# A change to a kernel

A Trainium2 kernel in Tile for eight cores. Each change is traced through the code before it is run; then its result is given, and at the end why.

## The inputs

From the reference program:

~~~python
D_MODEL = 1024
BATCH = 1
SEQ = 256
DEPTH = 1
DEC_BATCH = 1
DEC_SEQ = 1024
PAST_LEN = 128
SSD_D_INNER = 1024
SSD_HEAD_DIM = 64
SSD_N_HEADS = SSD_D_INNER // SSD_HEAD_DIM
SSD_N_GROUPS = 2
SSD_D_STATE = 64
SSD_CONV = 5
SSD_CHUNK = 128
SSD_CONV_DIM = SSD_D_INNER + 2 * SSD_N_GROUPS * SSD_D_STATE
ATTN_HEADS = 8
ATTN_HEAD_DIM = 64
ATTN_V_DIM = 2 * ATTN_HEAD_DIM
ATTN_QK_WIDTH = ATTN_HEADS * 2 * ATTN_HEAD_DIM
ATTN_V_WIDTH = ATTN_HEADS * ATTN_V_DIM
Q_BLOCK = 128
REL_BUCKETS = 32
REL_MAX_DIST = 128
PEER_N_KEYS = 128
PEER_N_EXPERTS = PEER_N_KEYS * PEER_N_KEYS
PEER_HEADS = 8
PEER_D_KEY = 128
PEER_TOPK = 16
PEER_TOKEN_BLOCK = 128
IN_WIDTH = SSD_D_INNER + SSD_CONV_DIM + 2 * SSD_N_HEADS + 2 * ATTN_QK_WIDTH + ATTN_V_WIDTH + 2 * D_MODEL
EPS = 1e-6
kernel_name = "hybrid_ssd_diffattn_peer_encoder"
~~~

## The kernel

This version passes the check below. Parts that the changes do not touch are left out, as marked.

~~~python
import numpy as np
import ml_dtypes
import concourse.bass as bass
import concourse.tile as tile
from concourse import mybir
BF = mybir.dt.bfloat16
F32 = mybir.dt.float32
U32 = mybir.dt.uint32
AL = mybir.AluOpType
AF = mybir.ActivationFunctionType
AX = mybir.AxisListType
ALL8 = [list(range(8))]
ALLAX = ("core_a", "core_b", "hbm")
DBG = None
EPS = 1e-6
def input_shard_spec():
    return {
        "rel_bias": (None, ALLAX),
        "dt_bias_f": (None, ALLAX),
        "dt_bias_b": (None, ALLAX),
        "a_log_f": (None, ALLAX),
        "a_log_b": (None, ALLAX),
        "d_skip": (None, ALLAX),
        "peer_u": (None, ALLAX, None),
        "peer_v": (None, ALLAX, None),
    }
def _consts():
    i = np.arange(128)
    r, c = i[:, None], i[None, :]
    parts = {}
    parts["ident"] = (r == c)
    parts["incf"] = (r <= c)
    parts["incb"] = (r >= c)
    parts["stf"] = (r > c)
    parts["stb"] = (r < c)
    parts["blk"] = ((r // 64) == (c // 64)) / 64.0
    parts["o128"] = np.full((128, 128), 1 / 128.0)
    parts["o512"] = np.full((128, 128), 1 / 512.0)
    parts["o1024"] = np.full((128, 128), 1 / 1024.0)
    parts["ones"] = np.ones((128, 128))
    parts["iota"] = np.broadcast_to(c, (128, 128))
    parts["iota16"] = np.broadcast_to(np.tile(np.arange(16), 16)[None, :], (128, 256))
    parts["hmask"] = ((r // 16) == (np.arange(128)[None, :] // 16))
    parts["tsel"] = ((r % 16) == np.arange(16)[None, :])
    off, o, arrs = {}, 0, []
    for k, a in parts.items():
        a = np.asarray(a, np.float32)
        off[k] = (o, a.shape[1])
        o += a.shape[1]
        arrs.append(a)
    return np.concatenate(arrs, 1).astype(ml_dtypes.bfloat16), off
def _buckets():
    x = np.arange(2048) - 1023
    n = np.abs(x)
    starts = [12, 16, 23, 32, 46, 64, 91]
    b = np.where(n < 8, n, 8 + sum((n >= s).astype(int) for s in starts))
    b = b + np.where(x > 0, 16, 0)
    return (np.arange(32)[:, None] == b[None, :]).astype(ml_dtypes.bfloat16)
def _flags():
    p = np.arange(128)[:, None]
    owner = np.concatenate([np.broadcast_to(np.arange(8)[None], (128, 8)), 4 * np.arange(2)[None] + p // 32], 1)
    return (np.arange(8)[:, None, None] == owner[None]).astype(np.float32)
def kernel(tc, ins, outs):
    nc = tc.nc
    V, S, P, G, Y = nc.vector, nc.scalar, nc.tensor, nc.gpsimd, nc.sync
    pid = nc.partition_id()
    pid = pid if not hasattr(pid, "snap") else pid
    cnp, coff = _consts()
    cdram = nc.inline_tensor(cnp, name="consts")
    bdram = nc.inline_tensor(_buckets(), name="buckets")
    fdram = nc.inline_tensor(_flags(), name="flags")
    const = tc.alloc_tile_pool(name="const", bufs=1)
    psum = tc.alloc_tile_pool(name="psum", bufs=4, space=bass.MemoryType.PSUM)
    dram = tc.alloc_tile_pool(name="dram", bufs=1, space=bass.MemoryType.DRAM)
    def ps(shape, dt=F32, tag="mm", bufs=4):
        return psum.tile(shape, dt, tag=tag, bufs=bufs, name=tag)
    def dump(name, ap, shape, dt):
        if DBG is not None:
            d = DBG(name, shape, dt)
            Y.dma_start(d[tuple(slice(None) for _ in shape)], ap)
    ct = const.tile([128, cnp.shape[1]], BF, name="ct")
    Y.dma_start(ct[:], cdram[:, :])
    def C(k, n=None):
        o, w = coff[k]
        return ct[:, o:o + (n or w)]
    ident = C("ident")
    flags = const.tile([128, 10], F32, name="flags")
    Y.dma_start(flags[:], fdram[bass.ds(pid, 1), :, :].rearrange("o p t -> p (o t)"))
    def col(name, ap_dram, n, dt=BF):
        t = const.tile([128, n], dt, name=name)
        Y.dma_start(t[:], ap_dram)
        return t
# ... lines 93 to 95 left out
    def tofloat(name, t, n):
        f = const.tile([128, n], F32, name=name)
        V.tensor_copy(f[:], t[:])
        return f
# ... lines 100 to 102 left out
    epst = const.tile([128, 1], F32, name="epst")
    V.memset(epst[:], EPS)
    def rsq(out, src):
        S.activation(out, src, AF.Ln, bias=epst[:])
        S.activation(out, out, AF.Exp, scale=-0.5)
    def half2(name, d):
        t = const.tile([128, 1], BF, name=name + "b")
        for m in range(2):
            Y.dma_start(t[m * 64:(m + 1) * 64, :], d[0, :].rearrange("(p o) -> p o", o=1))
        return tofloat(name, t, 1)
# ... lines 113 to 117 left out
    par = const.tile([128, 12], BF, name="par")
    for j, nme in enumerate(["dt_bias_f", "dt_bias_b", "a_log_f", "a_log_b"]):
        Y.dma_start(par[:, 2 * j:2 * j + 2], ins[nme][0:1, :].partition_broadcast(128) if False else ins[nme][0:1, :].broadcast_to([128, 2]))
    parf = const.tile([128, 8], F32, name="parf")
    V.tensor_copy(parf[:], par[:, 0:8])
    aneg = const.tile([128, 4], F32, name="aneg")
    S.activation(aneg[:], parf[:, 4:8], AF.Exp)
    V.tensor_scalar(aneg[:], aneg[:], -1.0, None, op0=AL.mult)
    dsk = const.tile([128, 1], BF, name="dsk")
# ... lines 127 to 129 left out
    cw = const.tile([128, 15], BF, name="cw")
    cb = const.tile([128, 3], BF, name="cb")
    grp = pid // 4
    cvw = ins["conv_w"][0, :, 0, :]
    cvb = ins["conv_b"][0, :]
    def lin(ap):
        return ap.rearrange("(p o) -> p o", o=1)
    with nc.allow_non_contiguous_dma("small params"):
# ... lines 138 to 146 left out
    lamt = const.tile([128, 4, 64], BF, name="lamt")
    for j, nme in enumerate(["lambda_q1", "lambda_k1", "lambda_q2", "lambda_k2"]):
        Y.dma_start(lamt[:, j, :], ins[nme][0:1, :].broadcast_to([128, 64]))
    lprod = const.tile([128, 2, 64], F32, name="lprod")
    lamf = const.tile([128, 2], F32, name="lamf")
    for j in range(2):
        V.tensor_tensor(lprod[:, j, :], lamt[:, 2 * j, :], lamt[:, 2 * j + 1, :], op=AL.mult)
    V.tensor_reduce(lamf[:], lprod[:], axis=AX.X, op=AL.add)
    S.activation(lamf[:], lamf[:], AF.Exp)
    nlam = const.tile([128, 1], F32, name="nlam")
    V.tensor_tensor(nlam[:], lamf[:, 1:2], lamf[:, 0:1], op=AL.subtract)
    V.tensor_scalar(nlam[:], nlam[:], -0.2, None, op0=AL.add)
    wk = tc.alloc_tile_pool(name="wk", bufs=2)
    ph1 = tc.alloc_tile_pool(name="ph1", bufs=1)
    uTp = tc.alloc_tile_pool(name="uTp", bufs=1, side="right")
    uT = uTp.tile([128, 8, 2048], BF, name="uT")
    ph1a = tc.alloc_tile_pool(name="ph1a", bufs=1, side="right")
    st1 = ph1a
    w_in = ins["w_in"][0]
    wz = ph1a.tile([128, 8, 128], BF, name="wz")
    wx = ph1a.tile([128, 8, 128], BF, name="wx")
    wB = ph1a.tile([128, 8, 128], BF, name="wB")
    wC = ph1a.tile([128, 8, 128], BF, name="wC")
    wq = ph1a.tile([128, 8, 128], BF, name="wq")
    wkk = ph1a.tile([128, 8, 128], BF, name="wkk")
    wv = ph1a.tile([128, 8, 132], BF, name="wv")
    def wsl(o, n):
        return w_in[:, bass.ds(o, n)].rearrange("(k p) c -> p k c", p=128)
    xnT = ph1a.tile([128, 8, 1280], BF, name="xnT")
    def norm_tile(src, n):
        xt = st1.tile([128, 1024], BF, tag="xt", name="xt", bufs=3)
        Y.dma_start(xt[:n, :], src)
        sq = st1.tile([128, 1024], BF, tag="sq", name="sq", bufs=2)
        ss = st1.tile([128, 1], F32, tag="ss", name="ss", bufs=3)
        S.activation(sq[:n, :], xt[:n, :], AF.Square, accum_out=ss[:n, :])
        rs = st1.tile([128, 1], F32, tag="rs", name="rs", bufs=3)
        S.activation(rs[:n, :], ss[:n, :], AF.Ln, bias=epst[:n, :], scale=1.0 / 1024)
        S.activation(rs[:n, :], rs[:n, :], AF.Exp, scale=-0.5)
        xs = st1.tile([128, 1024], BF, tag="xs", name="xs", bufs=3)
        V.tensor_scalar(xs[:n, :], xt[:n, :], rs[:n, :], None, op0=AL.mult)
        return xt, xs
    def transp(src, n):
        pt = ps([128, 8, 128], BF)
        for k in range(8):
            P.transpose(pt[:, k, :n], src[:n, k * 128:(k + 1) * 128], ident[:n, :n])
        return pt
    xp, xsam = ins["x_prompt"][0], ins["x_sample"][0]
    for i in range(10):
        src = xp[i * 128:(i + 1) * 128, :] if i < 2 else xsam[(i - 2) * 128:(i - 1) * 128, :]
        _, xs = norm_tile(src, 128)
        pt = transp(xs, 128)
# ... lines 198 to 212 left out
    xoT = const.tile([128, 8, 160], BF, name="xoT")
    xnoT = const.tile([128, 8, 160], BF, name="xnoT")
    for o, n, src in ((0, 128, xsam[bass.ds(pid * 128, 128), :]), (128, 32, xp[bass.ds(pid * 32, 32), :])):
        xt, xs = norm_tile(src, n)
        pt = transp(xt, n)
        S.copy(xoT[:, :, o:o + n], pt[:, :, :n])
        pt = transp(xs, n)
# ... lines 220 to 222 left out
    bo = ph1a.tile([32, 2048], BF, name="bo")
    Y.dma_start(bo[:], bdram[:, :])
    tb = ph1.tile([32, 1], BF, name="tb")
    Y.dma_start(tb[:], ins["rel_bias"][:, 0:1])
    b1 = ph1a.tile([128, 2048], BF, name="b1")
# ... lines 228 to 231 left out
    bd = dram.tile([129 * 2048], BF, name="bd")
    Y.dma_start(bd[0:128 * 2048].rearrange("(p l) -> p l", l=2048), b1[:])
    Bm = ph1.tile([128, 1920], BF, name="Bm")
    Y.dma_start(Bm[:], bd[127:127 + 128 * 2047].rearrange("(p l) -> p l", l=2047)[:, 0:1920])
    dump("Bm", Bm[:], [128, 1920], BF)
    CH = [(0, 256), (256, 512), (768, 512)]
    PADO = lambda t: t + 2 if t < 256 else t + 6
    cdiag = ph1a.tile([128, 15, 128], BF, name="cdiag")
# ... lines 240 to 242 left out
    for j, w in enumerate((wx, wB, wC)):
        raw = ph1a.tile([128, 1288], BF, name="raw%d" % j)
        for a, b in ((0, 2), (258, 262), (1286, 1288)):
            V.memset(raw[:, a:b], 0.0)
        for t0, n in CH:
# ... lines 248 to 252 left out
        cv = ph1.tile([128, 1280], BF, name="cv%d" % j)
        for t0, n in CH:
# ... lines 255 to 261 left out
    zs = ph1.tile([128, 1280], BF, name="zs")
    for t0, n in CH:
# ... lines 264 to 268 left out
    for j, (w, gn) in enumerate(((wq, qg), (wkk, kg))):
        t = ph1.tile([128, 1280], BF, name="qk%d" % j)
        for t0, n in CH:
# ... lines 272 to 274 left out
            sq = wk.tile([128, 512], BF, tag="sqk", name="sqk")
# ... lines 276 to 278 left out
            rs = wk.tile([128, 512], F32, tag="rsk", name="rsk", bufs=1)
# ... lines 280 to 283 left out
    vt = ph1.tile([128, 10, 128], BF, name="vt")
    dtr = ph1.tile([128, 10, 4], F32, name="dtr")
# ... lines 286 to 291 left out
    dts = ph1.tile([128, 10, 4], F32, name="dts")
    S.activation(dts[:], dtr[:], AF.Softplus)
    av = ph1.tile([128, 10, 4], BF, name="av")
    af = ph1.tile([128, 10, 4], F32, name="af")
# ... lines 296 to 307 left out
    projp = tc.alloc_tile_pool(name="proj", bufs=1, side="right")
    ssdp = tc.alloc_tile_pool(name="ssd", bufs=1, side="right")
    send1 = projp.tile([128, 8, 2, 160], BF, name="send1")
    rec1 = projp.tile([128, 8, 2, 160], BF, name="rec1")
    def send_view(which, i):
        if i >= 2:
            return send1[:, i - 2, which, 0:128]
        return send1[:, 4 * i:4 * i + 4, which, 128:160]
    def as_out(ap, i):
        return ap if i >= 2 else ap.rearrange("p (g t) -> p g t", g=4)
    pd = ps([128, 40])
    P.matmul(pd[:, 0:20], C("stf"), av[:, :, 0:2], start=True, stop=True)
    P.matmul(pd[:, 20:40], C("stb"), av[:, :, 2:4], start=True, stop=True)
    wst = ph1.tile([128, 10, 4], F32, name="wst")
    ed = ph1.tile([128, 2, 10, 2], F32, name="ed")
# ... lines 323 to 328 left out
    dec = ph1.tile([128, 10, 2], F32, name="dec")
    S.activation(dec[:], pd2[:].rearrange("p (c h) -> p c h", c=10), AF.Exp)
    Mt = ssdp.tile([128, 10, 4, 128], BF, name="Mt")
    Cp = ssdp.tile([128, 10, 2, 128], BF, name="Cp")
    Xd = ssdp.tile([128, 10, 4, 64], BF, name="Xd")
    stt = ssdp.tile([128, 10, 2, 64], F32, name="stt")
    msk = ct[:, coff["incf"][0]:coff["incf"][0] + 256].rearrange("p (d l) -> p d l", d=2)
    for c in range(10):
        cs = slice(c * 128, (c + 1) * 128)
        pt = ps([128, 2, 128], BF)
        P.transpose(pt[:, 0, :], xc[:, cs], ident)
        P.transpose(pt[:, 1, :], Bc[:, cs], ident)
        XB = wk.tile([128, 2, 128], BF, tag="XB", name="XB")
# ... lines 342 to 344 left out
        cbm = wk.tile([128, 2, 128], BF, tag="cbm", name="cbm")
        V.tensor_tensor(cbm[:], pcb[:].unsqueeze(1).to_broadcast([128, 2, 128]), msk, op=AL.mult)
        pseg = ps([128, 4, 128])
        for q in range(4):
            lm = wk.tile([128, 128], BF, tag="lm", name="lm", bufs=4)
            V.tensor_scalar(lm[:], C("stf" if q < 2 else "stb"), af[:, c, q:q + 1], None, op0=AL.mult)
            P.matmul(pseg[:, q, :], lm[:], C("incf" if q < 2 else "incb"), start=True, stop=True)
        E = wk.tile([128, 4, 128], BF, tag="E", name="E")
# ... lines 353 to 355 left out
        X = XB[:, 0, :].rearrange("p (h q) -> p h q", h=2).unsqueeze(1).to_broadcast([128, 2, 2, 64])
        V.tensor_tensor(Xd[:, c].rearrange("p (d h) q -> p d h q", d=2), X,
                        dts[:, c].rearrange("p (d h) -> p d h", d=2).unsqueeze(3).to_broadcast([128, 2, 2, 64]), op=AL.mult)
        Xw = wk.tile([128, 4, 64], BF, tag="Xw", name="Xw")
# ... lines 360 to 371 left out
        Ee = wk.tile([128, 2, 128], BF, tag="Ee", name="Ee")
        S.activation(Ee[:], pe[:], AF.Exp)
        V.tensor_tensor(Cp[:, c], Ee[:], Cc[:, cs].unsqueeze(1).to_broadcast([128, 2, 128]), op=AL.mult)
    prev = ssdp.tile([128, 10, 2, 64], F32, name="prev")
    prevb = ssdp.tile([128, 10, 2, 64], BF, name="prevb")
    for d, lo in ((0, 0), (1, 64)):
        hp = slice(lo, lo + 64)
        for c0, c1 in ((0, 2), (2, 10)):
# ... lines 380 to 386 left out
    for c in range(10):
        cs = slice(c * 128, (c + 1) * 128)
        py = ps([128, 128])
# ... lines 390 to 394 left out
        ysum = wk.tile([128, 128], F32, tag="ysum", name="ysum")
        V.scalar_tensor_tensor(ysum[:], xc[:, cs], dskf[:], py[:], op0=AL.mult, op1=AL.add)
        V.tensor_tensor(send_view(0, c), as_out(ysum[:], c), as_out(zs[:, cs], c), op=AL.mult)
    for i in range(10):
# ... lines 399 to 402 left out
        for m in range(2):
            mp = slice(m * 64, m * 64 + 64)
            p = ps([128, 1024], tag="big", bufs=2)
# ... lines 406 to 408 left out
            sf = wk.tile([128, 1024], F32, tag="sf", name="sf")
            mx = wk.tile([128, 1], F32, tag="mx", name="mx", bufs=4)
# ... lines 411 to 413 left out
            pt_ = wk.tile([128, 1024], BF, tag="P%d" % m, name="Pm")
            sm = wk.tile([128, 1], F32, tag="sm", name="sm", bufs=4)
            S.activation(pt_[:, :n_k], sf[:, :n_k], AF.Exp, bias=mx[:], accum_out=sm[:])
            r = wk.tile([128, 1], F32, tag="r", name="r", bufs=4)
            V.reciprocal(r[:], sm[:])
            d_ = wk.tile([128, 128], BF, tag="dg%d" % m, name="dg")
# ... lines 420 to 425 left out
        wT = wk.tile([128, 8, 128], BF, tag="wT", name="wT")
# ... lines 427 to 437 left out
        sq = wk.tile([128, 128], BF, tag="sqo", name="sqo")
        S.activation(sq[:], po[:], AF.Square)
        p2 = ps([128, 128])
        P.matmul(p2[:], C("o128"), sq[:], start=True, stop=True)
        rs = wk.tile([128, 128], F32, tag="rso", name="rso")
        rsq(rs[:], p2[:])
        V.scalar_tensor_tensor(send_view(1, i), as_out(po[:], i), slg[:], as_out(rs[:], i), op0=AL.mult, op1=AL.mult)
    dump("send1", send1[:], [128, 8, 2, 160], BF)
    u = ins["peer_u"][0]
    for e in range(16):
        ut = wk.tile([128, 1024], BF, tag="ut", name="ut")
        Y.dma_start(ut[:], u[e * 128:(e + 1) * 128, :])
        pt = transp(ut, 128)
        (V.tensor_copy if e % 2 else S.copy)(uT[:, :, e * 128:(e + 1) * 128], pt[:])
    th = projp.tile([128, 16, 160], BF, name="th")
    for j in range(8):
        wg = projp.tile([128, 8, 256], BF, tag="wg", name="wg", bufs=2)
# ... lines 455 to 459 left out
        S.activation(th[:, 2 * j:2 * j + 2, :], p[:], AF.Tanh, scale=0.5)
    pw = []
    for nme in ("w_ssd_proj", "w_attn_proj", "w_out", "peer_w_q"):
        if len(pw) == 3:
            break
        t = projp.tile([128, 8, 1024], BF, tag="pw", name="pw", bufs=3)
        if True:
            Y.dma_start(t[:], ins[nme][0].rearrange("(k p) c -> p k c", p=128))
        pw.append(t)
    ws, wa, wo = pw[:3]
    skn = projp.tile([128, 2, 64], BF, name="skn")
    Y.dma_start(skn[:], ins["peer_sub_keys"][0].rearrange("m k d -> k m d"))
    pt = ps([128, 128], BF)
    P.transpose(pt[:], skn[:].rearrange("p m d -> p (m d)"), ident)
    skT = projp.tile([128, 128], BF, name="skT")
    S.copy(skT[:], pt[:])
    ssdp.release()
    from concourse.kernels.custom_comms.mesh import tile_mesh_alltoall_device, tile_mesh_allgather_device
    tile_mesh_alltoall_device(tc, rec1[:].rearrange("p s w t -> p s (w t)"), send1[:].rearrange("p s w t -> p s (w t)"),
                              replica_groups=ALL8)
    ph1.release()
    wk.release()
    big = tc.alloc_tile_pool(name="big", bufs=1)
    pc = tc.alloc_tile_pool(name="pc", bufs=1)
    wk = tc.alloc_tile_pool(name="wkB", bufs=2)
    yn = pc.tile([128, 8, 160], BF, name="yn")
    rsg = pc.tile([128, 2, 160], F32, name="rsg")
    sqy = pc.tile([128, 8, 160], BF, name="sqy")
# ... lines 488 to 495 left out
    mix = pc.tile([128, 8, 160], BF, name="mix")
    for j in range(0, 8, 2):
        p1 = ps([128, 2, 160])
        p2 = ps([128, 2, 160])
# ... lines 500 to 505 left out
        m1 = wk.tile([128, 2, 160], F32, tag="m1", name="m1")
        m2 = wk.tile([128, 2, 160], F32, tag="m2", name="m2")
# ... lines 508 to 510 left out
    hT = pc.tile([128, 8, 160], F32, name="hT")
    sqh = pc.tile([128, 8, 160], BF, name="sqh")
    for j in range(0, 8, 2):
        p1 = ps([128, 2, 160])
# ... lines 515 to 523 left out
    rsh = pc.tile([128, 160], F32, name="rsh")
    rsq(rsh[:], ph[:])
    x2T = big.tile([128, 8, 160], BF, name="x2T")
    for j in range(8):
        V.scalar_tensor_tensor(x2T[:, j, :], hT[:, j, :], g2f[:, j:j + 1], rsh[:], op0=AL.mult, op1=AL.mult)
    hb = pc.tile([128, 8, 160], BF, name="hb")
    S.copy(hb[:], hT[:])
    dump("hT", hT[:], [128, 8, 160], F32)
    dump("x2T", x2T[:], [128, 8, 160], BF)
    x2a = big.tile([128, 8, 8, 160], BF, name="x2a")
    tile_mesh_allgather_device(tc, x2a[:].rearrange("p r k t -> p r (k t)"), x2T[:].rearrange("p k t -> p (k t)"),
                               "R p f -> S p R f", replica_groups=ALL8)
    hbp = pc.tile([128, 8, 128], BF, name="hbp")
    S.copy(hbp[:].rearrange("p k (g t) -> p k g t", g=4), hT[:, :, 128:160].unsqueeze(2).to_broadcast([128, 8, 4, 32]))
    htok = big.tile([128, 2, 1024], BF, name="htok")
    for w in range(2):
        for hf in range(2):
            p = ps([128, 512])
            for k in range(4):
                kk = hf * 4 + k
                l = hb[:, kk, 0:128] if w == 0 else hbp[:, kk, :]
                P.matmul(p[:, k * 128:(k + 1) * 128], l, ident, start=True, stop=True)
            S.copy(htok[:, w, hf * 512:(hf + 1) * 512], p[:])
    wpq = projp.tile([128, 8, 1024], BF, tag="pw", name="pw", bufs=3)
    Y.dma_start(wpq[:], ins["peer_w_q"][0].rearrange("(k p) c -> p k c", p=128))
    pq = pc.tile([128, 10, 8, 16], BF, name="pq")
    for j in range(0, 8, 2):
        p1 = ps([128, 2, 160])
        for jj in range(2):
            cs = slice((j + jj) * 128, (j + jj + 1) * 128)
            for k in range(8):
                P.matmul(p1[:, jj, :], wpq[:, k, cs], x2T[:, k, :], start=(k == 0), stop=(k == 7))
        S.copy(pq[:, :, j:j + 2, :].rearrange("p i h t -> p h i t"), p1[:].rearrange("p h (i t) -> p h i t", i=10))
    top = pc.tile([128, 10, 2, 16], F32, name="top")
    tix = pc.tile([128, 10, 2, 16], U32, name="tix")
    best = pc.tile([128, 10, 16], F32, name="best")
    pos = pc.tile([128, 10, 16], U32, name="pos")
    def top16(vals, idxs, src, scratch):
        V.max(vals[:, 0:8], src)
        V.max_index(idxs[:, 0:8], vals[:, 0:8], src)
        V.match_replace(scratch, vals[:, 0:8], src, -3e38)
        V.max(vals[:, 8:16], scratch)
        V.max_index(idxs[:, 8:16], vals[:, 8:16], scratch)
    for i in range(10):
        if i % 4 == 0:
            ni = min(4, 10 - i)
            sc = pc.tile([128, 2, 4, 128], F32, tag="sc", name="sc", bufs=3)
            for m in range(2):
                mp = slice(m * 64, m * 64 + 64)
                p = ps([128, 4, 128])
                for q in range(ni):
                    P.matmul(p[:, q, :], pq[mp, i + q].rearrange("p h t -> p (h t)"), skT[mp, :], start=True, stop=True)
                S.copy(sc[:, m, :ni, :], p[:, :ni, :])
        for m in range(2):
            scr = wk.tile([128, 128], F32, tag="scr", name="scr")
            top16(top[:, i, m], tix[:, i, m], sc[:, m, i % 4, :], scr[:])
        cand = wk.tile([128, 16, 16], F32, tag="cand", name="cand")
        V.tensor_tensor(cand[:], top[:, i, 0, :].unsqueeze(2).to_broadcast([128, 16, 16]),
                        top[:, i, 1, :].unsqueeze(1).to_broadcast([128, 16, 16]), op=AL.add)
        scr2 = wk.tile([128, 256], F32, tag="scr2", name="scr2")
        top16(best[:, i], pos[:, i], cand[:].rearrange("p a b -> p (a b)"), scr2[:])
    gate = pc.tile([128, 10, 16], F32, name="gate")
    gsum = pc.tile([128, 10], F32, name="gsum")
    V.tensor_tensor(gate[:], best[:], best[:, :, 0:1].to_broadcast([128, 10, 16]), op=AL.subtract)
    S.activation(gate[:], gate[:], AF.Exp)
    V.tensor_reduce(gsum[:], gate[:], axis=AX.X, op=AL.add)
    V.reciprocal(gsum[:], gsum[:])
    V.tensor_tensor(gate[:], gate[:], gsum[:].unsqueeze(2).to_broadcast([128, 10, 16]), op=AL.mult)
    ab = pc.tile([128, 2, 10, 16], U32, name="ab")
    V.tensor_scalar(ab[:, 0], pos[:], 4, None, op0=AL.logical_shift_right)
    V.tensor_scalar(ab[:, 1], pos[:], 15, None, op0=AL.bitwise_and)
    abf = pc.tile([128, 2, 10, 16], BF, name="abf")
    V.tensor_copy(abf[:], ab[:])
    tixf = pc.tile([128, 10, 2, 16], BF, name="tixf")
    V.tensor_copy(tixf[:], tix[:])
    vals = pc.tile([128, 3, 10, 16], BF, name="vals")
    V.tensor_copy(vals[:, 2], gate[:])
    i16 = C("iota16").rearrange("p (a b) -> p a b", a=16)
    for i in range(10):
        for m in range(2):
            eq = wk.tile([128, 16, 16], BF, tag="eq", name="eq")
            V.tensor_tensor(eq[:], abf[:, m, i, :].unsqueeze(2).to_broadcast([128, 16, 16]), i16, op=AL.is_equal)
            V.tensor_tensor(eq[:], eq[:], tixf[:, i, m, :].unsqueeze(1).to_broadcast([128, 16, 16]), op=AL.mult)
            with nc.allow_low_precision("one nonzero term"):
                V.tensor_reduce(vals[:, m, i, :], eq[:], axis=AX.X, op=AL.add)
    hm = C("hmask").rearrange("p (h j) -> p h j", h=8)
    tkc = big.tile([128, 3, 160], F32, name="tkc")
    pk = ps([128, 3, 160])
    for i in range(10):
        for w in range(3):
            ex = wk.tile([128, 8, 16], BF, tag="ex", name="ex", bufs=4)
            V.tensor_tensor(ex[:], vals[:, w, i, :].unsqueeze(1).to_broadcast([128, 8, 16]), hm, op=AL.mult)
            P.matmul(pk[:, w, i * 16:(i + 1) * 16], ex[:].rearrange("p h j -> p (h j)"), C("tsel"), start=True, stop=True)
    V.tensor_copy(tkc[:], pk[:])
    dump("tkc", tkc[:], [128, 3, 160], F32)
    wk.release()
    pc.release()
    projp.release()
    p2b = tc.alloc_tile_pool(name="p2b", bufs=1)
    p2a = tc.alloc_tile_pool(name="p2a", bufs=1, side="right")
    wk = p2a
    Gr = p2a.tile([128, 5, 8, 16, 32], BF, name="Gr")
    vv = p2b.tile([128, 16, 1024], BF, name="vv")
    Y.dma_start(vv[:], ins["peer_v"][0].rearrange("(e p) d -> p e d", p=128))
    for q in range(5):
        Gs = p2a.tile([128, 8, 16, 32], BF, tag="Gs", name="Gs", bufs=2)
        for t0 in range(0, 32, 4):
            p = ps([128, 4, 128])
            for t in range(t0, t0 + 4):
                A = wk.tile([128, 128], BF, tag="A", name="A", bufs=4)
                B = wk.tile([128, 128], BF, tag="B", name="B", bufs=4)
                tt = q * 32 + t
                V.tensor_scalar(A[:], C("iota"), tkc[:, 0, tt:tt + 1], tkc[:, 2, tt:tt + 1], op0=AL.is_equal, op1=AL.mult)
                V.tensor_scalar(B[:], C("iota"), tkc[:, 1, tt:tt + 1], None, op0=AL.is_equal)
                P.matmul(p[:, t - t0, :], B[:], A[:], start=True, stop=True)
            S.copy(Gs[:, :, :, t0:t0 + 4], p[:].rearrange("p t (s e) -> p s e t", s=8))
        tile_mesh_alltoall_device(tc, Gr[:, q].rearrange("p s e t -> p s (e t)"), Gs[:].rearrange("p s e t -> p s (e t)"),
                                  replica_groups=ALL8)
    W = p2b.tile([128, 16, 1280], BF, name="W")
    for e in range(16):
        for c0, r0, rn, o, n in ((0, 0, 4, 0, 128), (512, 4, 4, 0, 128), (1024, 0, 8, 128, 32)):
            p = ps([128, 512])
            for k in range(8):
                P.matmul(p[:, :rn * n], uT[:, k, e * 128:(e + 1) * 128], x2a[:, r0:r0 + rn, k, o:o + n], start=(k == 0), stop=(k == 7))
            S.activation(W[:, e, c0:c0 + rn * n], p[:, :rn * n], AF.Gelu)
        w_ = W[:, e, 0:1024].rearrange("p (r q t) -> p r q t", r=8, q=4)
        V.tensor_tensor(w_, w_, Gr[:, 0:4, :, e, :].rearrange("p q r t -> p r q t"), op=AL.mult)
        w_ = W[:, e, 1024:1280].rearrange("p (r t) -> p r t", r=8)
        V.tensor_tensor(w_, w_, Gr[:, 4, :, e, :], op=AL.mult)
    p2a.release()
    uTp.release()
    p2 = tc.alloc_tile_pool(name="p2", bufs=1, side="right")
    part = p2.tile([128, 8, 10, 128], BF, name="part")
    for ti in range(10):
        p = ps([128, 1024], tag="big", bufs=2)
        for e in range(16):
            l = W[:, e, ti * 128:(ti + 1) * 128]
            for hf in range(2):
                P.matmul(p[:, hf * 512:(hf + 1) * 512], l, vv[:, e, hf * 512:(hf + 1) * 512], start=(e == 0), stop=(e == 15))
        V.scalar_tensor_tensor(part[:, :, ti, :], htok[:, 0 if ti < 8 else 1, :].rearrange("p (s c) -> p s c", s=8), flags[:, ti:ti + 1],
                               p[:].rearrange("p (s c) -> p s c", s=8), op0=AL.mult, op1=AL.add)
    recf = p2.tile([128, 8, 10, 128], BF, name="recf")
    tile_mesh_alltoall_device(tc, recf[:].rearrange("p s t c -> p s (t c)"), part[:].rearrange("p s t c -> p s (t c)"),
                              replica_groups=ALL8)
    fin = p2.tile([128, 10, 128], BF, name="fin")
    for ti in range(10):
        with nc.allow_low_precision("final rounding"):
            V.tensor_reduce(fin[:, ti, :], recf[:, :, ti, :].rearrange("p r c -> p c r"), axis=AX.X, op=AL.add)
    fall = p2.tile([128, 8, 10, 128], BF, name="fall")
    tile_mesh_allgather_device(tc, fall[:].rearrange("p r t c -> p r (t c)"), fin[:].rearrange("p t c -> p (t c)"),
                               "R p f -> S p R f", replica_groups=ALL8)
    for ti in range(10):
        dst = outs[1][0, ti * 128:(ti + 1) * 128, :] if ti < 8 else outs[0][0, (ti - 8) * 128:(ti - 7) * 128, :]
        Y.dma_start(dst.rearrange("p (r c) -> p r c", r=8), fall[:, :, ti, :])
    p2.release()
    p2b.release()
    big.release()
    dram.release()
    psum.release()
    const.release()
~~~

## The check

Each version is built for the chip and then run in the instruction-level simulator with its race detector on. The run must end, and the outputs must be finite and agree with the reference within bounds. A version can fail by a data race, a semaphore race, a deadlock, NaN or inf, wrong values, a read of memory that it has not written, or a refusal by the build. The simulator fills memory that was never written with NaN and refuses most reads of bytes that still belong to an earlier tile. Tile gives a tile its slot at its first write; tiles of one tag take their slots in the order in which the code first writes them, while other ready work may be reordered; a deadlock over slots is found when the kernel is built.

## Change 1, to the kernel above

~~~diff
--- before.py
+++ after.py
@@ -39,7 +39,7 @@
     parts["o1024"] = np.full((128, 128), 1 / 1024.0)
     parts["ones"] = np.ones((128, 128))
     parts["iota"] = np.broadcast_to(c, (128, 128))
-    parts["iota16"] = np.broadcast_to(np.tile(np.arange(16), 16)[None, :], (128, 256))
+    parts["iota16"] = np.broadcast_to(np.repeat(np.arange(16), 16)[None, :], (128, 256))
     parts["hmask"] = ((r // 16) == (np.arange(128)[None, :] // 16))
     parts["tsel"] = ((r % 16) == np.arange(16)[None, :])
     off, o, arrs = {}, 0, []
@@ -58,7 +58,8 @@
     return (np.arange(32)[:, None] == b[None, :]).astype(ml_dtypes.bfloat16)
 def _flags():
     p = np.arange(128)[:, None]
-    owner = np.concatenate([np.broadcast_to(np.arange(8)[None], (128, 8)), 4 * np.arange(2)[None] + p // 32], 1)
+    two = 2 * np.arange(4)[None] + p // 64
+    owner = np.concatenate([two, two, 4 * np.arange(2)[None] + p // 32], 1)
     return (np.arange(8)[:, None, None] == owner[None]).astype(np.float32)
 def kernel(tc, ins, outs):
     nc = tc.nc
@@ -71,9 +72,10 @@
     fdram = nc.inline_tensor(_flags(), name="flags")
     const = tc.alloc_tile_pool(name="const", bufs=1)
     psum = tc.alloc_tile_pool(name="psum", bufs=4, space=bass.MemoryType.PSUM)
+    pmm = [tc.alloc_tile_pool(name="pmm", bufs=4, space=bass.MemoryType.PSUM)]
     dram = tc.alloc_tile_pool(name="dram", bufs=1, space=bass.MemoryType.DRAM)
     def ps(shape, dt=F32, tag="mm", bufs=4):
-        return psum.tile(shape, dt, tag=tag, bufs=bufs, name=tag)
+        return (psum if tag == "big" else pmm[0]).tile(shape, dt, tag=tag, bufs=bufs, name=tag)
     def dump(name, ap, shape, dt):
         if DBG is not None:
             d = DBG(name, shape, dt)
@@ -159,7 +161,7 @@
     wk = tc.alloc_tile_pool(name="wk", bufs=2)
     ph1 = tc.alloc_tile_pool(name="ph1", bufs=1)
     uTp = tc.alloc_tile_pool(name="uTp", bufs=1, side="right")
-    uT = uTp.tile([128, 8, 2048], BF, name="uT")
+    uT = [uTp.tile([128, 8, 512], BF, tag="uT", name="uT", bufs=4) for _ in range(4)]
     ph1a = tc.alloc_tile_pool(name="ph1a", bufs=1, side="right")
     st1 = ph1a
     w_in = ins["w_in"][0]
@@ -448,7 +450,7 @@
         ut = wk.tile([128, 1024], BF, tag="ut", name="ut")
         Y.dma_start(ut[:], u[e * 128:(e + 1) * 128, :])
         pt = transp(ut, 128)
-        (V.tensor_copy if e % 2 else S.copy)(uT[:, :, e * 128:(e + 1) * 128], pt[:])
+        (V.tensor_copy if e % 2 else S.copy)(uT[e // 4][:, :, e % 4 * 128:e % 4 * 128 + 128], pt[:])
     th = projp.tile([128, 16, 160], BF, name="th")
     for j in range(8):
         wg = projp.tile([128, 8, 256], BF, tag="wg", name="wg", bufs=2)
@@ -460,8 +462,6 @@
         S.activation(th[:, 2 * j:2 * j + 2, :], p[:], AF.Tanh, scale=0.5)
     pw = []
     for nme in ("w_ssd_proj", "w_attn_proj", "w_out", "peer_w_q"):
-        if len(pw) == 3:
-            break
         t = projp.tile([128, 8, 1024], BF, tag="pw", name="pw", bufs=3)
         if True:
             Y.dma_start(t[:], ins[nme][0].rearrange("(k p) c -> p k c", p=128))
@@ -471,7 +471,7 @@
     Y.dma_start(skn[:], ins["peer_sub_keys"][0].rearrange("m k d -> k m d"))
     pt = ps([128, 128], BF)
     P.transpose(pt[:], skn[:].rearrange("p m d -> p (m d)"), ident)
-    skT = projp.tile([128, 128], BF, name="skT")
+    skT = const.tile([128, 128], BF, name="skT")
     S.copy(skT[:], pt[:])
     ssdp.release()
     from concourse.kernels.custom_comms.mesh import tile_mesh_alltoall_device, tile_mesh_allgather_device
@@ -526,158 +526,172 @@
     x2T = big.tile([128, 8, 160], BF, name="x2T")
     for j in range(8):
         V.scalar_tensor_tensor(x2T[:, j, :], hT[:, j, :], g2f[:, j:j + 1], rsh[:], op0=AL.mult, op1=AL.mult)
-    hb = pc.tile([128, 8, 160], BF, name="hb")
-    S.copy(hb[:], hT[:])
+    hbd = pc.tile([128, 3, 8, 128], BF, name="hbd")
+    for c in range(3):
+        n, o = (64, 64 * c) if c < 2 else (32, 128)
+        (S.copy if c else V.tensor_copy)(hbd[:, c].rearrange("p k (g t) -> p k g t", t=n),
+                                         hT[:, :, o:o + n].unsqueeze(2).to_broadcast([128, 8, 128 // n, n]))
     dump("hT", hT[:], [128, 8, 160], F32)
     dump("x2T", x2T[:], [128, 8, 160], BF)
     x2a = big.tile([128, 8, 8, 160], BF, name="x2a")
     tile_mesh_allgather_device(tc, x2a[:].rearrange("p r k t -> p r (k t)"), x2T[:].rearrange("p k t -> p (k t)"),
                                "R p f -> S p R f", replica_groups=ALL8)
-    hbp = pc.tile([128, 8, 128], BF, name="hbp")
-    S.copy(hbp[:].rearrange("p k (g t) -> p k g t", g=4), hT[:, :, 128:160].unsqueeze(2).to_broadcast([128, 8, 4, 32]))
-    htok = big.tile([128, 2, 1024], BF, name="htok")
-    for w in range(2):
-        for hf in range(2):
-            p = ps([128, 512])
-            for k in range(4):
-                kk = hf * 4 + k
-                l = hb[:, kk, 0:128] if w == 0 else hbp[:, kk, :]
-                P.matmul(p[:, k * 128:(k + 1) * 128], l, ident, start=True, stop=True)
-            S.copy(htok[:, w, hf * 512:(hf + 1) * 512], p[:])
-    wpq = projp.tile([128, 8, 1024], BF, tag="pw", name="pw", bufs=3)
-    Y.dma_start(wpq[:], ins["peer_w_q"][0].rearrange("(k p) c -> p k c", p=128))
-    pq = pc.tile([128, 10, 8, 16], BF, name="pq")
+    wpq = pw[3]
+    pq = big.tile([128, 10, 8, 16], BF, name="pq")
     for j in range(0, 8, 2):
         p1 = ps([128, 2, 160])
         for jj in range(2):
             cs = slice((j + jj) * 128, (j + jj + 1) * 128)
             for k in range(8):
                 P.matmul(p1[:, jj, :], wpq[:, k, cs], x2T[:, k, :], start=(k == 0), stop=(k == 7))
-        S.copy(pq[:, :, j:j + 2, :].rearrange("p i h t -> p h i t"), p1[:].rearrange("p h (i t) -> p h i t", i=10))
-    top = pc.tile([128, 10, 2, 16], F32, name="top")
-    tix = pc.tile([128, 10, 2, 16], U32, name="tix")
-    best = pc.tile([128, 10, 16], F32, name="best")
-    pos = pc.tile([128, 10, 16], U32, name="pos")
+        (S.copy if j % 4 else V.tensor_copy)(pq[:, :, j:j + 2, :].rearrange("p i h t -> p h i t"), p1[:].rearrange("p h (i t) -> p h i t", i=10))
+    htok = big.tile([128, 3, 1024], BF, name="htok")
+    for c in range(3):
+        for hf in range(2):
+            p = ps([128, 512])
+            for k in range(4):
+                P.matmul(p[:, k * 128:(k + 1) * 128], hbd[:, c, hf * 4 + k, :], ident, start=True, stop=True)
+            S.copy(htok[:, c, hf * 512:(hf + 1) * 512], p[:])
+    wk.release()
+    pc.release()
+    projp.release()
+    pmm[0].release()
+    pmm[0] = tc.alloc_tile_pool(name="pgh", bufs=2, space=bass.MemoryType.PSUM)
+    pr = tc.alloc_tile_pool(name="pr", bufs=1)
+    p2 = tc.alloc_tile_pool(name="p2", bufs=1, side="right")
+    W = p2.tile([128, 16, 1280], BF, name="W")
+    vv = p2.tile([128, 16, 1024], BF, name="vv")
+    Y.dma_start(vv[:], ins["peer_v"][0].rearrange("(e p) d -> p e d", p=128))
     def top16(vals, idxs, src, scratch):
         V.max(vals[:, 0:8], src)
         V.max_index(idxs[:, 0:8], vals[:, 0:8], src)
         V.match_replace(scratch, vals[:, 0:8], src, -3e38)
         V.max(vals[:, 8:16], scratch)
         V.max_index(idxs[:, 8:16], vals[:, 8:16], scratch)
-    for i in range(10):
-        if i % 4 == 0:
-            ni = min(4, 10 - i)
-            sc = pc.tile([128, 2, 4, 128], F32, tag="sc", name="sc", bufs=3)
+    hm = C("hmask").rearrange("p (h j) -> p h j", h=8)
+    i16 = C("iota16").rearrange("p (a b) -> p a b", a=16)
+    iorep = pr.tile([128, 128, 8], BF, name="iorep")
+    V.tensor_copy(iorep[:], C("iota").unsqueeze(2).to_broadcast([128, 128, 8]))
+    def route(q):
+        sc = pr.tile([128, 2, 2, 128], F32, tag="sc", name="sc", bufs=2)
+        for m in range(2):
+            mp = slice(m * 64, m * 64 + 64)
+            p = ps([128, 2, 128], tag="g", bufs=2)
+            for i in range(2):
+                P.matmul(p[:, i, :], pq[mp, 2 * q + i].rearrange("p h t -> p (h t)"), skT[mp, :], start=True, stop=True)
+            S.copy(sc[:, m], p[:])
+        top = pr.tile([128, 2, 2, 16], F32, tag="top", name="top", bufs=2)
+        tix = pr.tile([128, 2, 2, 16], U32, tag="tix", name="tix", bufs=2)
+        for i in range(2):
             for m in range(2):
-                mp = slice(m * 64, m * 64 + 64)
-                p = ps([128, 4, 128])
-                for q in range(ni):
-                    P.matmul(p[:, q, :], pq[mp, i + q].rearrange("p h t -> p (h t)"), skT[mp, :], start=True, stop=True)
-                S.copy(sc[:, m, :ni, :], p[:, :ni, :])
-        for m in range(2):
-            scr = wk.tile([128, 128], F32, tag="scr", name="scr")
-            top16(top[:, i, m], tix[:, i, m], sc[:, m, i % 4, :], scr[:])
-        cand = wk.tile([128, 16, 16], F32, tag="cand", name="cand")
-        V.tensor_tensor(cand[:], top[:, i, 0, :].unsqueeze(2).to_broadcast([128, 16, 16]),
-                        top[:, i, 1, :].unsqueeze(1).to_broadcast([128, 16, 16]), op=AL.add)
-        scr2 = wk.tile([128, 256], F32, tag="scr2", name="scr2")
-        top16(best[:, i], pos[:, i], cand[:].rearrange("p a b -> p (a b)"), scr2[:])
-    gate = pc.tile([128, 10, 16], F32, name="gate")
-    gsum = pc.tile([128, 10], F32, name="gsum")
-    V.tensor_tensor(gate[:], best[:], best[:, :, 0:1].to_broadcast([128, 10, 16]), op=AL.subtract)
-    S.activation(gate[:], gate[:], AF.Exp)
-    V.tensor_reduce(gsum[:], gate[:], axis=AX.X, op=AL.add)
-    V.reciprocal(gsum[:], gsum[:])
-    V.tensor_tensor(gate[:], gate[:], gsum[:].unsqueeze(2).to_broadcast([128, 10, 16]), op=AL.mult)
-    ab = pc.tile([128, 2, 10, 16], U32, name="ab")
-    V.tensor_scalar(ab[:, 0], pos[:], 4, None, op0=AL.logical_shift_right)
-    V.tensor_scalar(ab[:, 1], pos[:], 15, None, op0=AL.bitwise_and)
-    abf = pc.tile([128, 2, 10, 16], BF, name="abf")
-    V.tensor_copy(abf[:], ab[:])
-    tixf = pc.tile([128, 10, 2, 16], BF, name="tixf")
-    V.tensor_copy(tixf[:], tix[:])
-    vals = pc.tile([128, 3, 10, 16], BF, name="vals")
-    V.tensor_copy(vals[:, 2], gate[:])
-    i16 = C("iota16").rearrange("p (a b) -> p a b", a=16)
-    for i in range(10):
-        for m in range(2):
-            eq = wk.tile([128, 16, 16], BF, tag="eq", name="eq")
-            V.tensor_tensor(eq[:], abf[:, m, i, :].unsqueeze(2).to_broadcast([128, 16, 16]), i16, op=AL.is_equal)
-            V.tensor_tensor(eq[:], eq[:], tixf[:, i, m, :].unsqueeze(1).to_broadcast([128, 16, 16]), op=AL.mult)
-            with nc.allow_low_precision("one nonzero term"):
-                V.tensor_reduce(vals[:, m, i, :], eq[:], axis=AX.X, op=AL.add)
-    hm = C("hmask").rearrange("p (h j) -> p h j", h=8)
-    tkc = big.tile([128, 3, 160], F32, name="tkc")
-    pk = ps([128, 3, 160])
-    for i in range(10):
-        for w in range(3):
-            ex = wk.tile([128, 8, 16], BF, tag="ex", name="ex", bufs=4)
-            V.tensor_tensor(ex[:], vals[:, w, i, :].unsqueeze(1).to_broadcast([128, 8, 16]), hm, op=AL.mult)
-            P.matmul(pk[:, w, i * 16:(i + 1) * 16], ex[:].rearrange("p h j -> p (h j)"), C("tsel"), start=True, stop=True)
-    V.tensor_copy(tkc[:], pk[:])
-    dump("tkc", tkc[:], [128, 3, 160], F32)
-    wk.release()
-    pc.release()
-    projp.release()
-    p2b = tc.alloc_tile_pool(name="p2b", bufs=1)
-    p2a = tc.alloc_tile_pool(name="p2a", bufs=1, side="right")
-    wk = p2a
-    Gr = p2a.tile([128, 5, 8, 16, 32], BF, name="Gr")
-    vv = p2b.tile([128, 16, 1024], BF, name="vv")
-    Y.dma_start(vv[:], ins["peer_v"][0].rearrange("(e p) d -> p e d", p=128))
-    for q in range(5):
-        Gs = p2a.tile([128, 8, 16, 32], BF, tag="Gs", name="Gs", bufs=2)
-        for t0 in range(0, 32, 4):
-            p = ps([128, 4, 128])
-            for t in range(t0, t0 + 4):
-                A = wk.tile([128, 128], BF, tag="A", name="A", bufs=4)
-                B = wk.tile([128, 128], BF, tag="B", name="B", bufs=4)
-                tt = q * 32 + t
-                V.tensor_scalar(A[:], C("iota"), tkc[:, 0, tt:tt + 1], tkc[:, 2, tt:tt + 1], op0=AL.is_equal, op1=AL.mult)
-                V.tensor_scalar(B[:], C("iota"), tkc[:, 1, tt:tt + 1], None, op0=AL.is_equal)
-                P.matmul(p[:, t - t0, :], B[:], A[:], start=True, stop=True)
-            S.copy(Gs[:, :, :, t0:t0 + 4], p[:].rearrange("p t (s e) -> p s e t", s=8))
-        tile_mesh_alltoall_device(tc, Gr[:, q].rearrange("p s e t -> p s (e t)"), Gs[:].rearrange("p s e t -> p s (e t)"),
+                scr = pr.tile([128, 128], F32, tag="scr", name="scr", bufs=1)
+                top16(top[:, i, m], tix[:, i, m], sc[:, m, i, :], scr[:])
+        cand = pr.tile([128, 2, 16, 16], F32, tag="cand", name="cand", bufs=1)
+        best = pr.tile([128, 2, 16], F32, tag="best", name="best", bufs=2)
+        pos = pr.tile([128, 2, 16], U32, tag="pos", name="pos", bufs=2)
+        for i in range(2):
+            V.tensor_tensor(cand[:, i], top[:, i, 0].unsqueeze(2).to_broadcast([128, 16, 16]),
+                            top[:, i, 1].unsqueeze(1).to_broadcast([128, 16, 16]), op=AL.add)
+            scr2 = pr.tile([128, 256], F32, tag="scr2", name="scr2", bufs=1)
+            top16(best[:, i], pos[:, i], cand[:, i].rearrange("p a b -> p (a b)"), scr2[:])
+        gate = pr.tile([128, 2, 16], F32, tag="gate", name="gate", bufs=2)
+        gsum = pr.tile([128, 2], F32, tag="gsum", name="gsum", bufs=2)
+        vals = pr.tile([128, 3, 2, 16], BF, tag="vals", name="vals", bufs=2)
+        V.tensor_tensor(gate[:], best[:], best[:, :, 0:1].to_broadcast([128, 2, 16]), op=AL.subtract)
+        S.activation(gate[:], gate[:], AF.Exp)
+        V.tensor_reduce(gsum[:], gate[:], axis=AX.X, op=AL.add)
+        V.reciprocal(gsum[:], gsum[:])
+        V.tensor_tensor(vals[:, 2], gate[:], gsum[:].unsqueeze(2).to_broadcast([128, 2, 16]), op=AL.mult)
+        ab = pr.tile([128, 2, 2, 16], U32, tag="ab", name="ab", bufs=1)
+        V.tensor_scalar(ab[:, :, 0], pos[:], 4, None, op0=AL.logical_shift_right)
+        V.tensor_scalar(ab[:, :, 1], pos[:], 15, None, op0=AL.bitwise_and)
+        abf = pr.tile([128, 4, 16], BF, tag="abf", name="abf", bufs=2)
+        V.tensor_copy(abf[:], ab[:].rearrange("p i m k -> p (i m) k"))
+        tixf = pr.tile([128, 4, 16], BF, tag="tixf", name="tixf", bufs=2)
+        V.tensor_copy(tixf[:], tix[:].rearrange("p i m k -> p (i m) k"))
+        eq = pr.tile([128, 4, 16, 16], BF, tag="eq", name="eq", bufs=1)
+        V.tensor_tensor(eq[:], abf[:].unsqueeze(2).to_broadcast([128, 4, 16, 16]),
+                        i16.unsqueeze(1).to_broadcast([128, 4, 16, 16]), op=AL.is_equal)
+        G.tensor_tensor(eq[:], eq[:], tixf[:].unsqueeze(3).to_broadcast([128, 4, 16, 16]), op=AL.mult)
+        for w in (8, 4, 2):
+            V.tensor_tensor(eq[:, :, 0:w], eq[:, :, 0:w], eq[:, :, w:2 * w], op=AL.add)
+        V.tensor_tensor(vals[:, 0:2].rearrange("p m i k -> p i m k"), eq[:, :, 0].rearrange("p (i m) k -> p i m k", m=2),
+                        eq[:, :, 1].rearrange("p (i m) k -> p i m k", m=2), op=AL.add)
+        pk = ps([128, 3, 2, 16], tag="g", bufs=2)
+        for i in range(2):
+            ex = pr.tile([128, 3, 8, 16], BF, tag="ex", name="ex", bufs=2)
+            V.tensor_tensor(ex[:], vals[:, :, i].unsqueeze(2).to_broadcast([128, 3, 8, 16]),
+                            hm.unsqueeze(1).to_broadcast([128, 3, 8, 16]), op=AL.mult)
+            for w in range(3):
+                P.matmul(pk[:, w, i, :], ex[:, w].rearrange("p h j -> p (h j)"), C("tsel"), start=True, stop=True)
+        tk = pr.tile([128, 3, 4, 8], BF, tag="tk", name="tk", bufs=2)
+        S.copy(tk[:], pk[:].rearrange("p w i (a b) -> p w (i a) b", b=8))
+        Gs = p2.tile([128, 8, 16, 32], BF, tag="Gs", name="Gs", bufs=2)
+        for t8 in range(4):
+            A = p2.tile([128, 128, 8], BF, tag="A", name="A", bufs=2)
+            B = p2.tile([128, 128, 8], BF, tag="B", name="B", bufs=2)
+            bc = lambda w: tk[:, w, t8].unsqueeze(1).to_broadcast([128, 128, 8])
+            V.tensor_tensor(A[:], iorep[:], bc(0), op=AL.is_equal)
+            (G if t8 % 2 else V).tensor_tensor(A[:], A[:], bc(2), op=AL.mult)
+            V.tensor_tensor(B[:], iorep[:], bc(1), op=AL.is_equal)
+            for t0 in (0, 4):
+                p = ps([128, 4, 128], tag="g", bufs=2)
+                for t in range(4):
+                    P.matmul(p[:, t, :], B[:, :, t0 + t], A[:, :, t0 + t], start=True, stop=True)
+                S.copy(Gs[:, :, :, t8 * 8 + t0:t8 * 8 + t0 + 4], p[:].rearrange("p t (s e) -> p s e t", s=8))
+        gr = p2.tile([128, 8, 16, 32], BF, tag="Gr", name="Gr", bufs=2)
+        tile_mesh_alltoall_device(tc, gr[:].rearrange("p s e t -> p s (e t)"), Gs[:].rearrange("p s e t -> p s (e t)"),
                                   replica_groups=ALL8)
-    W = p2b.tile([128, 16, 1280], BF, name="W")
-    for e in range(16):
-        for c0, r0, rn, o, n in ((0, 0, 4, 0, 128), (512, 4, 4, 0, 128), (1024, 0, 8, 128, 32)):
-            p = ps([128, 512])
-            for k in range(8):
-                P.matmul(p[:, :rn * n], uT[:, k, e * 128:(e + 1) * 128], x2a[:, r0:r0 + rn, k, o:o + n], start=(k == 0), stop=(k == 7))
-            S.activation(W[:, e, c0:c0 + rn * n], p[:, :rn * n], AF.Gelu)
-        w_ = W[:, e, 0:1024].rearrange("p (r q t) -> p r q t", r=8, q=4)
-        V.tensor_tensor(w_, w_, Gr[:, 0:4, :, e, :].rearrange("p q r t -> p r q t"), op=AL.mult)
-        w_ = W[:, e, 1024:1280].rearrange("p (r t) -> p r t", r=8)
-        V.tensor_tensor(w_, w_, Gr[:, 4, :, e, :], op=AL.mult)
-    p2a.release()
+        return gr
+    CHK = ((0, 64, 512), (64, 64, 512), (128, 32, 256))
+    for c, (o, n, w) in enumerate(CHK):
+        Gr = [route(2 * c + u) for u in range(2 if c < 2 else 1)]
+        for e in range(16):
+            p = ps([128, 512], tag="h", bufs=2)
+            for k in range(8):
+                P.matmul(p[:, :w], uT[e // 4][:, k, e % 4 * 128:e % 4 * 128 + 128], x2a[:, :, k, o:o + n], start=(k == 0), stop=(k == 7))
+            S.activation(W[:, e, c * 512:c * 512 + w], p[:, :w], AF.Gelu)
+        for u, gr in enumerate(Gr):
+            w_ = W[:, :, c * 512:c * 512 + w].rearrange("p e (r t) -> p e r t", r=8)[:, :, :, u * 32:(u + 1) * 32]
+            V.tensor_tensor(w_, w_, gr[:].rearrange("p r e t -> p e r t"), op=AL.mult)
+    for c, (o, n, w) in enumerate(CHK):
+        nt = w // 128
+        fw = nt * 128
+        part = uTp.tile([128, 8, 512], BF, tag="uT", name="part", bufs=4)[:].rearrange("p a b -> p (a b)")
+        for ti in range(nt):
+            p = ps([128, 1024], tag="big", bufs=2)
+            for e in range(16):
+                l = W[:, e, c * 512 + ti * 128:c * 512 + (ti + 1) * 128]
+                for hf in range(2):
+                    P.matmul(p[:, hf * 512:(hf + 1) * 512], l, vv[:, e, hf * 512:(hf + 1) * 512], start=(e == 0), stop=(e == 15))
+            V.scalar_tensor_tensor(part[:, ti * 1024:(ti + 1) * 1024], htok[:, c], flags[:, 4 * c + ti:4 * c + ti + 1],
+                                   p[:], op0=AL.mult, op1=AL.add)
+        recf = uTp.tile([128, 8, 512], BF, tag="uT", name="recf", bufs=4)[:].rearrange("p a b -> p (a b)")[:, 0:8 * fw].rearrange("p (s f) -> p s f", s=8)
+        tile_mesh_alltoall_device(tc, recf, part[:, 0:8 * fw].rearrange("p (s f) -> p s f", s=8), replica_groups=ALL8)
+        fin = p2.tile([128, 512], BF, tag="fin", name="fin", bufs=2)
+        if c < 2:
+            with nc.allow_low_precision("final rounding"):
+                V.tensor_reduce(fin[:, :fw], recf.rearrange("p r f -> p f r"), axis=AX.X, op=AL.add)
+        else:
+            p = ps([128, 512], tag="g", bufs=2)
+            for r in range(8):
+                P.matmul(p[:, :fw], ident, recf[:, r, :], start=(r == 0), stop=(r == 7))
+            V.tensor_copy(fin[:, :fw], p[:, :fw])
+        fall = uTp.tile([128, 8, 512], BF, tag="uT", name="fall", bufs=4)[:].rearrange("p a b -> p (a b)")
+        tile_mesh_allgather_device(tc, fall[:, 0:8 * fw].rearrange("p (s f) -> p s f", s=8), fin[:, :fw],
+                                   "R p f -> S p R f", replica_groups=ALL8)
+        src = fall[:, 0:8 * fw].rearrange("p (n d) -> p n d", d=1024)
+        if c < 2:
+            dst = outs[1][0].rearrange("(n h q t) d -> h q t n d", h=2, q=2, t=64)
+            for h in range(2):
+                Y.dma_start(dst[h, c], src[h * 64:(h + 1) * 64])
+        else:
+            Y.dma_start(outs[0][0].rearrange("(n p) d -> p n d", p=128), src)
+    p2.release()
     uTp.release()
-    p2 = tc.alloc_tile_pool(name="p2", bufs=1, side="right")
-    part = p2.tile([128, 8, 10, 128], BF, name="part")
-    for ti in range(10):
-        p = ps([128, 1024], tag="big", bufs=2)
-        for e in range(16):
-            l = W[:, e, ti * 128:(ti + 1) * 128]
-            for hf in range(2):
-                P.matmul(p[:, hf * 512:(hf + 1) * 512], l, vv[:, e, hf * 512:(hf + 1) * 512], start=(e == 0), stop=(e == 15))
-        V.scalar_tensor_tensor(part[:, :, ti, :], htok[:, 0 if ti < 8 else 1, :].rearrange("p (s c) -> p s c", s=8), flags[:, ti:ti + 1],
-                               p[:].rearrange("p (s c) -> p s c", s=8), op0=AL.mult, op1=AL.add)
-    recf = p2.tile([128, 8, 10, 128], BF, name="recf")
-    tile_mesh_alltoall_device(tc, recf[:].rearrange("p s t c -> p s (t c)"), part[:].rearrange("p s t c -> p s (t c)"),
-                              replica_groups=ALL8)
-    fin = p2.tile([128, 10, 128], BF, name="fin")
-    for ti in range(10):
-        with nc.allow_low_precision("final rounding"):
-            V.tensor_reduce(fin[:, ti, :], recf[:, :, ti, :].rearrange("p r c -> p c r"), axis=AX.X, op=AL.add)
-    fall = p2.tile([128, 8, 10, 128], BF, name="fall")
-    tile_mesh_allgather_device(tc, fall[:].rearrange("p r t c -> p r (t c)"), fin[:].rearrange("p t c -> p (t c)"),
-                               "R p f -> S p R f", replica_groups=ALL8)
-    for ti in range(10):
-        dst = outs[1][0, ti * 128:(ti + 1) * 128, :] if ti < 8 else outs[0][0, (ti - 8) * 128:(ti - 7) * 128, :]
-        Y.dma_start(dst.rearrange("p (r c) -> p r c", r=8), fall[:, :, ti, :])
-    p2.release()
-    p2b.release()
+    pr.release()
     big.release()
     dram.release()
+    pmm[0].release()
     psum.release()
     const.release()
~~~

### Trace

1. The diff in order.
- `iota16`: `np.tile` becomes `np.repeat`.
- `_flags`: columns 0-7 become `two, two`.
- PSUM: tag `big` stays in `psum`; the rest moves to `pmm`, later `pgh` (tags `g`, `h`).
- `uT`: one tile becomes four of tag `uT`, bufs=4.
- `pw`: a fourth tile, `wpq`, on three slots. `skT` moves to `const`.
- `hb`/`hbp` become `hbd`; `htok` gets three sections; `pq` moves to `big`.
- Routing becomes `route(q)`, 32 tokens per call, with `gr` at bufs=2.
- The expert phase runs in chunks of 64, 64 and 32 tokens; `part`, `recf` and `fall` reuse tag `uT`; output DMAs and pool releases follow.

2. SBUF in the last phase, bytes per partition.
- `p2`: W 40960, vv 32768, Gs 2x8192, A and B 4x2048, gr 2x8192, fin 2x1024, in all 116736.
- `uTp`: 4x8192 = 32768.
- `big`: x2T 2560, x2a 20480, pq 2560, htok 6144, in all 31744.
- `pr`: iorep 2048, sc 4096, top and tix 1024, scr 512, cand 2048, best and pos 512, scr2 1024, gate 256, gsum 64, vals 384, ab 256, abf and tixf 512, eq 2048, ex 1536, tk 384, in all 16704.
- Printed `const`: ct 3616, xoT and xnoT 5120, lamt and lprod 1024, skT 256, flags 64, nine small tiles 288, in all 10368.

The total is 208320. The Trainium skill's SBUF page puts usable space near 208 KiB, so about 4,500 bytes remain. Some `const` tiles are in left-out lines; the visible kind (`[128, n]` parameters with small n) costs 32 or 64 bytes each, and dozens would fit. Narrow, but it fits on what is printed.

3. PSUM. `big` is 4 KiB per partition, two banks, times two: four banks. `mm` has four slots of one bank. After `pmm[0].release()`, `g` takes 2 and `h` takes 2. The sum is eight, exactly the PSUM size. The largest `g` tile, `[128, 4, 128]` fp32, is 2048 bytes: one bank.

4. Does `wpq` deadlock on three `pw` slots? It needs the slot of `ws`, freed after the mixing matmuls. Those need `rec1`, from the first all-to-all, plus `th` and the other weights. None of these reads `wpq`. The `skn` load follows on `Y`, but `skT` is read only by `route`, and ready work may be scheduled ahead of a load that lacks a slot. `wa` and `wo` precede `wpq` in the tag order. No cycle appears.

5. Does the `uT` tag cycle? The first four tiles are written in order by `e // 4` = 0, 1, 2, 3. `part` of c=0 waits for `uT[0]`, last read at c=2, e=3. `recf` takes `uT[1]`, `fall` takes `uT[2]`, and `part` of c=1 takes `uT[3]`. Then `recf`1 takes `part`0, `fall`1 takes `recf`0, `part`2 takes `fall`0 after its output DMAs, `recf`2 takes `part`1 and `fall`2 takes `recf`1. Each wait points to earlier work, and the chunk loop over `CHK` with the GELU ends before any `part` is written.

6. The select by index. `i16[a, b]` is now a. `abf.unsqueeze(2)` gives `eq[im, a, k] = (abf[k] == a)`; `tixf.unsqueeze(3)` multiplies by `tix[a]`. Folds with w = 8, 4, 2 leave a = 0, 1, and the last add joins them. Has an element been left out? 16 to 8 to 4 to 2 to 1: no. One term is nonzero and at most 127, so bf16 is exact. Is the bf16 add refused as low precision? The earlier passing code writes bf16 `part` with `op1=AL.add` outside any allowance, and these are elementwise adds rather than reductions.

7. Order in `vals`. `ab`, `tix`, `abf` and `tixf` all run (i, m). The output view `p m i k -> p i m k` puts m=0 in `vals[:, 0]`, matching the shift by 4, and m=1 in `vals[:, 1]`, matching the mask 15. The gate goes to `vals[:, 2]`, rounded to bf16 as before.

8. Tokens. `pk[:, w, i, :]` holds 16 tokens; the copy splits them to `(i a) b`, so `tk[:, w, t8, b]` is token 8*t8+b: t8=0 gives 0..7, t8=3 gives 24..31. One selected bf16 value passes each sum, so bf16 `tk` loses nothing. `A[:, :, t0+t]` and `B` are matmul operands with step 8 in the free dimension; dim 0 still gives the partitions. The output `B.T @ A` has second key on partitions, first key free, as before. Every matmul here is its own start/stop group, so bits cleared in the bank spoil no pending sum.

9. Engines. The two `G.tensor_tensor` instructions have SBUF operands only, so the rule that GpSimd cannot touch PSUM is met. Their neighbours on Vector share `eq` and `A`; Tile tracks these accesses, so the folds and matmuls wait. All Vector inputs in these operations start at partition 0, and views have at most three free dimensions.

10. Chunk columns. `route(2c+u)` reads `pq` at i = 2q and 2q+1: q=0 tokens 0..31, q=3 tokens 96..127, q=4 tokens 128..159. W column is c*512 + r*64 + u*32 + t, while `x2a[:, :, k, o:o+n]` runs r then token; for c=2, 1024 + r*32 + t. The multiply slices the same `u*32`. With two `gr` slots, `route(2)` must await the c=0 multiplies. A peer's remote write could be early; Tile's model names the collective's ready signals that peers wait for, so the local slot wait holds the peer, though the helper body is not printed.

11. Residual. For c<2, row p of tile ti is rank 2*ti + p//64, exactly `two`; columns 4*c+ti give 0..3, 4..7, 8..9. `hbd` repeats own tokens o..o+n-1, so `htok[:, c]` row g*64+t is the right token when the flag is 1. For c=2, 4*ti + p//32 fits the third set.

12. Exchange and output. For c=0, `fw` = 512 and shard s is flat columns 512s..512s+511 of (ti, d); the gather restores that flat order. For c=2, `fw` = 256 and 2048 columns form n=2. PE sums eight `recf` sections in one `g` bank, start at r=0 and stop at r=7, fp32. Token (2n+h)*128 + c*64 + t equals the `(n h q t)` split with q=c; `dst[h, c]` is `[64, 4, 1024]`, as is `src[h*64:...]`. Prompt row ti*128+p is owner*32 + p%32. All rows get written.

13. Moved names. `pq`, `htok` and `x2a` lie in `big`, `skT` in `const`; all outlive `projp.release()`. `hbd` is consumed before `pc.release()`. Releases run `p2`, `uTp` on the right and `pr`, `big` on the left, in stack order.

14. No fault was met. The riskiest new access is the reuse of `gr` and tag `uT` as remote receive buffers, closed by the per-slot waits with ready signals; the space margin of about 4,500 bytes comes second. The forecast is a pass.

Verdict before the run: it passes the check (chance of passing: 77 in 100).

### Result

The version passed the check.

## Why change 1 passed

A near version deadlocked:

~~~text
concourse.bass_interp.DeadlockException: Deadlock detected!
Tile Gr_3463 (needed by I-3465, InstRemoteDMABroadcastHostgenTriggerAnt from custom_comms/mesh.py::135) is waiting for a slot of tag 'Gr' (without tag= or offset=, a tile's tag is its name) of pool 'p2' (bufs=2); all of that tag's slots are held by Gr_3137, Gr_3300.
Tile Gs_3720 (needed by I-3731, InstTensorCopy from kernel.py::639) is waiting for a slot of tag 'Gs' (without tag= or offset=, a tile's tag is its name) of pool 'p2' (bufs=2); all of that tag's slots are held by Gs_3394, Gs_3557.
[cut]
~~~

From that version to this one (the hunks that bear on the fault; 3 others are left out):

~~~diff
--- before.py
+++ after.py
@@ -73,7 +73,8 @@
     const = tc.alloc_tile_pool(name="const", bufs=1)
     psum = tc.alloc_tile_pool(name="psum", bufs=4, space=bass.MemoryType.PSUM)
+    pmm = [tc.alloc_tile_pool(name="pmm", bufs=4, space=bass.MemoryType.PSUM)]
     dram = tc.alloc_tile_pool(name="dram", bufs=1, space=bass.MemoryType.DRAM)
     def ps(shape, dt=F32, tag="mm", bufs=4):
-        return psum.tile(shape, dt, tag=tag, bufs=bufs, name=tag)
+        return (psum if tag == "big" else pmm[0]).tile(shape, dt, tag=tag, bufs=bufs, name=tag)
     def dump(name, ap, shape, dt):
         if DBG is not None:
@@ -570,10 +573,9 @@
     iorep = pr.tile([128, 128, 8], BF, name="iorep")
     V.tensor_copy(iorep[:], C("iota").unsqueeze(2).to_broadcast([128, 128, 8]))
-    Gr = []
-    for q in range(5):
+    def route(q):
         sc = pr.tile([128, 2, 2, 128], F32, tag="sc", name="sc", bufs=2)
         for m in range(2):
             mp = slice(m * 64, m * 64 + 64)
-            p = ps([128, 2, 128])
+            p = ps([128, 2, 128], tag="g", bufs=2)
             for i in range(2):
                 P.matmul(p[:, i, :], pq[mp, 2 * q + i].rearrange("p h t -> p (h t)"), skT[mp, :], start=True, stop=True)
@@ -616,5 +618,5 @@
         V.tensor_tensor(vals[:, 0:2].rearrange("p m i k -> p i m k"), eq[:, :, 0].rearrange("p (i m) k -> p i m k", m=2),
                         eq[:, :, 1].rearrange("p (i m) k -> p i m k", m=2), op=AL.add)
-        pk = ps([128, 3, 2, 16])
+        pk = ps([128, 3, 2, 16], tag="g", bufs=2)
         for i in range(2):
             ex = pr.tile([128, 3, 8, 16], BF, tag="ex", name="ex", bufs=2)
@@ -634,5 +636,5 @@
             V.tensor_tensor(B[:], iorep[:], bc(1), op=AL.is_equal)
             for t0 in (0, 4):
-                p = ps([128, 4, 128])
+                p = ps([128, 4, 128], tag="g", bufs=2)
                 for t in range(4):
                     P.matmul(p[:, t, :], B[:, :, t0 + t], A[:, :, t0 + t], start=True, stop=True)
@@ -641,15 +643,16 @@
         tile_mesh_alltoall_device(tc, gr[:].rearrange("p s e t -> p s (e t)"), Gs[:].rearrange("p s e t -> p s (e t)"),
                                   replica_groups=ALL8)
-        Gr.append(gr)
+        return gr
     CHK = ((0, 64, 512), (64, 64, 512), (128, 32, 256))
     for c, (o, n, w) in enumerate(CHK):
+        Gr = [route(2 * c + u) for u in range(2 if c < 2 else 1)]
         for e in range(16):
-            p = ps([128, 512])
+            p = ps([128, 512], tag="h", bufs=2)
             for k in range(8):
                 P.matmul(p[:, :w], uT[e // 4][:, k, e % 4 * 128:e % 4 * 128 + 128], x2a[:, :, k, o:o + n], start=(k == 0), stop=(k == 7))
             S.activation(W[:, e, c * 512:c * 512 + w], p[:, :w], AF.Gelu)
-        for u in range(2 if c < 2 else 1):
+        for u, gr in enumerate(Gr):
             w_ = W[:, :, c * 512:c * 512 + w].rearrange("p e (r t) -> p e r t", r=8)[:, :, :, u * 32:(u + 1) * 32]
-            V.tensor_tensor(w_, w_, Gr[2 * c + u][:].rearrange("p r e t -> p e r t"), op=AL.mult)
+            V.tensor_tensor(w_, w_, gr[:].rearrange("p r e t -> p e r t"), op=AL.mult)
     for c, (o, n, w) in enumerate(CHK):
         nt = w // 128
~~~

The place most likely to break is the `Gr` tag of pool `p2`: five `route` calls fill tiles of that tag, but bufs=2. What keeps it right is `Gr = [route(2 * c + u) for u in range(2 if c < 2 else 1)]` inside the chunk loop. At most two `gr` tiles are produced before the `V.tensor_tensor(w_, w_, gr[:]...)` multiplies of that chunk, their last readers, and those come before the next `route` in the code. Chunks 0, 1 and 2 need 2, 2 and 1 slots.

The near version ran `for q in range(5)` first, with `Gr.append(gr)`, and read the tiles only in the later chunk loop. The diff shows this, and the message shows its result: `Gr_3463` waits while `Gr_3137` and `Gr_3300` hold both slots. `Gs_3720` is stuck on the two `Gs` slots; likely their all-to-alls cannot run while `Gr` is stuck.

The near version also drew the GELU tiles from the same `mm` tag as the routing. First writes within a tag follow code order, so chunk 0's `p` tiles stood behind those of all five routing passes, and the multiplies that free `Gr` could not be reached. This version gives `g` and `h` separate tags and moves the call. Which of the two alone would suffice was not run.

On a chip. No chip run of this version is shown, and a pass in the simulator leaves that open.

The trace in hindsight. The forecast was right. Step 10 decided it: "With two `gr` slots, `route(2)` must await the c=0 multiplies", together with step 3's separate `g` and `h` tags. It did not say why those multiplies can be reached: the call's place inside the chunk loop puts them before `route(2)` in code order. Step 14 names the `gr` reuse but credits slot waits, which the near version had as well. Recounted: the printed SBUF tiles sum to 208320, with about 4,500 bytes left before the left-out `const` tiles, and the PSUM sum is eight banks. Step 2 rested partly on left-out `const` tiles, and step 10 on the unprinted collective body. The pass settles that the space fits and that the `wpq` and `uT` slots form no cycle.

To carry over. When tiles of a tag with bufs=2 are made in a loop of five and read later, check that nothing those readers of the first two need waits for the third's first write, above all that no other tag shared by producers and readers puts those readers behind later producers.
